# A change to a kernel

A Trainium2 kernel in raw Bass. Each change is traced through the code before it is run; then its result is given, and at the end why.

## The inputs

From the reference program:

~~~python
D_MODEL = 1024
BATCH = 1
SEQ = 1024
DEPTH = 1
DEC_BATCH = 8
DEC_SEQ = 8
PAST_LEN = 2048
PAGE_SIZE = 128
D_ATTN = D_MODEL // 2
D_CONV = D_MODEL - D_ATTN
HEAD_DIM = 64
N_HEADS = D_ATTN // HEAD_DIM
N_KV_HEADS = 2
KV_DIM = N_KV_HEADS * HEAD_DIM
WINDOW = 128
BLOCK = 128
CONV_WIDTH = 31
CONV_GROUPS = 8
MEM_LEN = 256
MEM_HEADS = 4
MEM_HEAD_DIM = D_MODEL // MEM_HEADS
N_GROUPS = 4
EXPERTS_PER_GROUP = 8
N_EXPERTS = N_GROUPS * EXPERTS_PER_GROUP
TOP_K = 2
D_EXPERT = D_MODEL // 4
D_IN = D_ATTN + 2 * KV_DIM + 2 * D_CONV
EPS = 1e-6
NEG_INF = -1e30
kernel_name = 'hymba_swa_conformer_hmoe_step'
~~~

The reference program's inputs, by name, type and shape:

~~~text
x_prompt: float32 [1, 1024, 1024]
x_sample: float32 [8, 8, 1024]
cache_swa_k: float32 [1, 8, 128, 2, 64]
cache_swa_v: float32 [1, 8, 128, 2, 64]
state_conv: float32 [1, 8, 30, 512]
cache_mem_k: float32 [1, 8, 256, 4, 256]
cache_mem_v: float32 [1, 8, 256, 4, 256]
mem_prompt: float32 [1, 256, 1024]
norm_mix_g: float32 [1, 1024]
w_in: float32 [1, 1024, 1792]
q_norm_g: float32 [1, 64]
k_norm_g: float32 [1, 64]
attn_sinks: float32 [1, 8]
conv_dw_w: float32 [1, 31, 512]
conv_dw_b: float32 [1, 512]
conv_ln_g: float32 [1, 512]
conv_ln_b: float32 [1, 512]
w_out: float32 [1, 1024, 1024]
norm_xa_g: float32 [1, 1024]
norm_mem_g: float32 [1, 1024]
w_mq: float32 [1, 1024, 1024]
w_mk: float32 [1, 1024, 1024]
w_mv: float32 [1, 1024, 1024]
mq_norm_g: float32 [1, 256]
mk_norm_g: float32 [1, 256]
w_mo: float32 [1, 1024, 1024]
norm_ffn_g: float32 [1, 1024]
w_router_group: float32 [1, 1024, 4]
b_router_group: float32 [1, 4]
w_router_expert: float32 [1, 1024, 32]
b_router_expert: float32 [1, 32]
w_exp_gate: float32 [1, 32, 1024, 256]
w_exp_up: float32 [1, 32, 1024, 256]
w_exp_down: float32 [1, 32, 256, 1024]
~~~

## The kernel

This version passes the check below. Parts that the changes do not touch are left out, as marked.

~~~python
import numpy as np
import concourse.bass as bass
from concourse import mybir
from contextlib import ExitStack
D = 1024
DC = D // 128
SEQ, DEC_B, DEC_T = 1024, 8, 8
NS = DEC_B * DEC_T
NTOK = SEQ + NS
HEADS, HD, KVH = 8, 64, 2
CONV, TAPS = 512, 31
CC = CONV // 128
# ... lines 13 to 17 left out
NT = 9
# ... lines 19 to 69 left out
def rows_of(s):
    return NS if s == 0 else 128
def build(nc, i, o):
# ... lines 73 to 78 left out
    with ctx:
# ... lines 80 to 85 left out
        G = sb("G", 12800)
        cst = sb("cst", 256)
        ident, meanw = cst[:, 0:128], cst[:, 128:256]
# ... lines 89 to 103 left out
        st = sb("st", 96)
# ... lines 105 to 122 left out
        XR = [view(G, 4096 + 1024 * r, D) for r in range(4)]
        Z = view(G, 8192, D)
        HT = view(G, 9216, DC, 128)
        QN = view(G, 10240, 512)
        QT = view(G, 10752, 4, 128)
        KT = [view(G, 11264 + 128 * r, 128) for r in range(3)]
        VV = [view(G, 11648 + 128 * r, 128) for r in range(3)]
        KN = view(G, 12032, 128)
        TMP = view(G, 12160, 512)
        LND = view(G, 12672, 128)
        S = view(W, RMO, HEADS, 256)
        PT = view(W, RMO + 2048, 2, HEADS, 128)
        PTS = view(W, RMO + 2048, 2, KVH, 4 * NS)
# ... lines 136 to 210 left out
        B = [ctx.enter_context(nc.psum_tensor(f"bank{k}", [128, 512], f32)) for k in range(8)]
# ... lines 212 to 225 left out
        M = {n: sem(n) for n in """c_in memg_in small_in bc_in win_in wout_in wmq_in wmo_in dist_in wr_in skv_in rconst_in
            moved_out vec_tdone vec_ready mhalf_ready mean_eps
            x_sq x_rs z_ready zt_done ht_ready
            mk_done mv_done mk_sq mk_ssq mk_rs mk_normed mkn_ready mv_ready mkt_done mktA_ready mktD_ready mem_out
            pq_done pub_done qn_ready kn_ready v_ready kvu_out
            ub_sig u_ready qT_done uT_done kT_done qT_ready uT_ready kT_ready
            skt_done skt_ready qp2_zero qp2_ready sst_done sst_ready
            sc_done s_ready nm_ready s_exp p_ready ptA_done ptD_done ptA_ready ptD_ready pvA_done pvD_done otA_ready ot2D_ready
# ... lines 234 to 239 left out
        AFTER, ALIAS = {}, {}
        for name, (first, count) in {
            "q2_sq": ("mk_sq", 4),
            "q2_ssq": ("qk_ssq", 2 + 2 * NT),
# ... lines 244 to 247 left out
            "sc2_done": ("sc_done", 4 * NT),
            "s2_exp": ("s_exp", 9 * NT),
            "nm2_ready": ("nm_ready", NT),
            "p2_ready": ("p_ready", NT),
            "pt2A_done": ("ptA_done", 2 * NT - 1),
            "pt2D_done": ("ptD_done", 2 * NT - 1),
            "pt2A_ready": ("ptA_ready", 2 * NT - 1),
            "pt2D_ready": ("ptD_ready", 2 * NT - 1),
            "pv2A_done": ("pvA_done", NT),
            "pv2D_done": ("pvD_done", NT),
            "ot2A_ready": ("otA_ready", NT),
            "mo_done": ("wo_done", 2 * NT),
            "x2_ready": ("x1_ready", 2 * NT),
            "mq_done": ("pq_done", NT),
            "den_ready": ("vec_ready", 3),
            "ln_scaled": ("mktA_ready", 2),
            "qk_ssq": ("mk_ssq", 2),
# ... lines 265 to 301 left out
        x_in, x1_in, x1_out, x2_out = ring("x_in", 4), ring("x1_in", 4), ring("x1_out", 4), ring("x2_out", 4)
# ... lines 303 to 307 left out
            g, j = n // PER_PASS - 1, 3 * (n % PER_PASS - 2)
            return [] if g < 0 or g >= PASSES - 1 or j < 0 else [2 * NT * g + j + c for c in range(3)]
        def bc(ap, n, axis):
            if axis == 2:
                return ap[:, :, None].to_broadcast([ap.shape[0], ap.shape[1], n])
            return ap[:, None, :].to_broadcast([ap.shape[0], n, ap.shape[1]])
        def key_range(s):
            return (0, 192) if s == 0 else (128, 256) if s == 1 else (0, 256)
        def load_expert(eng, e, u, landed):
            if isinstance(e, int):
                g, up, dn = i["w_exp_gate"][0, e], i["w_exp_up"][0, e], i["w_exp_down"][0, e]
            else:
# ... lines 320 to 337 left out
        def _(sp):
# ... lines 339 to 342 left out
            sp.dma_start(XR[0], mem[0:128, :]).then_inc(x_in[0], 16)
# ... lines 344 to 346 left out
            sp.dma_start(XR[1], mem[128:256, :]).then_inc(x_in[1], 16)
# ... lines 348 to 361 left out
            for s in range(2):
                sp.dma_start(XR[s + 2][0:rows_of(s), :], x_rows(s)).then_inc(x_in[s + 2], 16)
# ... lines 364 to 386 left out
            for it in range(NT + 2):
                s1, s3 = it, it - 2
                if s3 >= 0:
                    sp.wait_ge(M["x1_ready"], 2 * s3 + 2)
                    k = (s3 + 2) % 4
                    sp.dma_start(tok_rows(x1_d, s3), XR[k][0:rows_of(s3), :]).then_inc(x1_out[k], 16)
                if 2 <= it + 2 < NT:
# ... lines 394 to 398 left out
                    sp.dma_start(XR[k], x_rows(it + 2)).then_inc(x_in[k], 16)
                if s1 == 0:
                    sp.wait_ge(M["kn_ready"], 1)
                    sp.wait_ge(M["v_ready"], 1)
                    sp.wait_ge(M["u_ready"], 1)
                    for b in range(DEC_B):
                        rows = slice(b * DEC_T, (b + 1) * DEC_T)
                        sp.dma_start(o["swa_k_s"][0, b, 128 - DEC_T:128].rearrange("t h d -> t (h d)"), KN[rows, :]).then_inc(M["kvu_out"], 16)
                        sp.dma_start(o["swa_v_s"][0, b, 128 - DEC_T:128].rearrange("t h d -> t (h d)"), VV[0][rows, :]).then_inc(M["kvu_out"], 16)
                        sp.dma_start(o["conv_s"][0, b, PAST - DEC_T:PAST], U[rows, :]).then_inc(M["kvu_out"], 16)
                if s1 == NT - 1:
                    sp.wait_ge(M["kn_ready"], NT)
                    sp.wait_ge(M["v_ready"], NT)
                    sp.wait_ge(M["u_ready"], NT)
                    sp.dma_start(o["swa_k_p"][0, 0].rearrange("t h d -> t (h d)"), KN).then_inc(M["kvu_out"], 16)
                    sp.dma_start(o["swa_v_p"][0, 0].rearrange("t h d -> t (h d)"), VV[(NT - 1) % 3]).then_inc(M["kvu_out"], 16)
# ... lines 415 to 419 left out
                if s1 == 3:
                    sp.wait_ge(M["pvA_done"], 1)
                    sp.wait_ge(M["pvD_done"], 1)
                    sp.wait_ge(M["s_ready"], 8)
                    load_rows(sp, w_mq, i["w_mq"][0], M["wmq_in"])
                if s3 == 6 or s3 == 7:
                    s = s3 - 6
                    sp.wait_ge(x1_out[s], 32)
                    sp.dma_start(XR[s][0:rows_of(s), :], tok_rows(x1_d, s)).then_inc(x1_in[s], 16)
# ... lines 429 to 435 left out
            for it in range(NT + 2):
# ... lines 437 to 445 left out
                if 2 <= it + 2 < NT:
# ... lines 447 to 449 left out
                    sp.dma_start(XR[k], tok_rows(x1_d, it + 2)).then_inc(x1_in[k], 16)
# ... lines 451 to 458 left out
                if 0 <= s2 < NT:
                    sp.wait_ge(M["x2_ready"], AFTER["x2_ready"] + 2 * s2 + 2)
                    if s2 <= 4:
                        sp.dma_start(tok_rows(x2_d, s2), XR[s2 % 4][0:rows_of(s2), :]).then_inc(x2_out[s2 % 4], 16)
# ... lines 463 to 504 left out
        def _(pool):
# ... lines 506 to 514 left out
            def norm_x(n, rows):
                pool.wait_ge(M["x_sq"], n + 1)
                rsqrt(st[0:rows, n % 2:n % 2 + 1], st[0:rows, 2 + n % 2:3 + n % 2], "x_rs", 1.0 / D)
            norm_x(0, 128)
            pool.wait_ge(M["mk_ssq"], 1)
            rsqrt(st[:, 4:8], st[:, 8:12], "mk_rs", 1.0 / MHD)
            norm_x(1, 128)
# ... lines 522 to 527 stand in the diff
                    n = rows_of(s3)
                    pool.wait_ge(M["lnr_ready"], s3 + 1)
                    rsqrt(st[0:n, 90:91], st[0:n, 91:92], "ln_rs", 1.0)
                if s1 < NT:
# ... lines 532 to 538 stand in the diff
            pool.wait_ge(M["wo_done"], 2 * NT)
            pool.memset(PTP, 0.0).then_inc(M["ptp_zero"], 1)
            for it in range(NT + 2):
                s1, s2, s3 = it, it - 1, it - 2
# ... lines 543 to 550 left out
                if s1 + 1 < NT:
                    norm_x(s1 + NT + 3, rows_of(s1 + 1))
# ... lines 553 to 596 left out
        def _(pe):
            pe.wait_ge(M["c_in"], 16)
            pe.wait_ge(M["memg_in"], 16)
            pe.transpose(B[6][:, 0:8], STAGE[0:8, :], ident[0:8, 0:8]).then_inc(M["vec_tdone"], 1)
            def turn_z(n, rows, banks=(1, 0)):
                pe.wait_ge(M["z_ready"], n + 1)
                if n >= 1:
                    pe.wait_ge(M["ht_ready"], 2 * n)
                for half in range(2):
# ... lines 606 to 608 left out
                    mm.then_inc(M["zt_done"], 1)
# ... lines 610 to 623 left out
            for m in range(2):
                turn_z(m, 128)
                pe.wait_ge(M["ht_ready"], 2 * m + 2)
# ... lines 627 to 635 left out
                if m == 0:
# ... lines 637 to 639 left out
                    for c in range(CC):
                        mm = pe.transpose(B[6][:, 64 + 32 * c:64 + 32 * c + TAPS], DWS[0:TAPS, c * 128:(c + 1) * 128], ident[0:TAPS, 0:TAPS])
# ... lines 642 to 657 left out
                for half in range(2):
                    for c in range(4):
                        k = 4 * half + c
                        mm = pe.transpose(B[6 + half][:, c * 128:(c + 1) * 128], MK_N[:, k // 2, (k % 2) * 128:(k % 2) * 128 + 128], ident)
                    mm.then_inc(M["mkt_done"], 1)
            pe.wait_ge(M["mktA_ready"], 2)
            pe.wait_ge(M["mktD_ready"], 2)
            for it in range(NT + 2):
                s1, s2, s3 = it, it - 1, it - 2
                if s1 < NT:
                    n1 = rows_of(s1)
                    if s1 >= 2:
                        pe.wait_ge(M["ptA_ready"], 2 * (s1 - 1) - (1 if s1 >= 3 else 0))
                        pe.wait_ge(M["ptD_ready"], 2 * (s1 - 1) - (1 if s1 >= 3 else 0))
                    if s1:
                        pe.wait_ge(M["u_ready"], s1)
                    turn_z(s1 + 2, n1, (5, 4) if s1 else (1, 0))
                if 0 <= s2 < NT:
                    n2 = rows_of(s2)
                    pe.wait_ge(M["qn_ready"], s2 + 1)
                    if s2 == 0:
# ... lines 679 to 684 stand in the diff
                    pe.wait_ge(M["u_ready"], s2 + 1)
                    if s2 >= 2:
                        pe.wait_ge(M["ln_scaled"], AFTER["ln_scaled"] + s2 - 1)
# ... lines 688 to 696 stand in the diff
                        for b in range(DEC_B):
                            rows, at = slice(32 * (b % 4), 32 * (b % 4) + 32), 256 * (b // 4)
                            for kv in range(KVH):
                                part = slice(64 * kv, 64 * kv + 64)
                                lhs = QTS[part, b, :, :].rearrange("p j t -> p (j t)")
                                pe.matmul(B[2 + kv][rows, at:at + 128], lhs, SKT[part, b, :], start=True, stop=True)
                                mm = pe.matmul(B[2 + kv][rows, at + 128:at + 192], lhs, KT[0][part, 0:n2], start=True, stop=True)
                                if b == DEC_B - 1:
                                    mm.then_inc(M["sc_done"], 2)
                    else:
                        for j in range(4):
                            for kt in ([0] if s2 >= 2 else []) + [1]:
                                for kv in range(KVH):
                                    part = slice(64 * kv, 64 * kv + 64)
                                    at = 256 * (j % 2) + 128 * kt
                                    mm = pe.matmul(B[2 + 2 * kv + j // 2][:, at:at + 128], QT[part, j, :], KT[(s2 - 1 + kt) % 3][part, :], start=True, stop=True)
                                    if kt and j % 2 == 1:
                                        mm.then_inc(M["sc_done"], 1)
# ... lines 715 to 724 left out
                if s1 < NT:
                    pe.wait_ge(M["ht_ready"], 2 * (s1 + 3))
# ... lines 727 to 730 left out
                    project(B[2], 0, 512, w_in, n1).then_inc(M["pq_done"], 1)
                    if s2 >= 0:
                        pe.wait_ge(M["s_ready"], 8 * s2 + (6 if s2 else 8))
                    project(B[3], 512, 768, w_in, n1).then_inc(M["pkv_done"], 1)
                    if s3 >= 0:
                        ln_variance(s3)
                    project(B[4], 1280, 1792, w_in, n1).then_inc(M["pub_done"], 1)
# ... lines 738 to 741 left out
                    project(B[5], 768, 1280, w_in, n1).then_inc(M["pua_done"], 1)
# ... lines 743 to 756 left out
                if 0 <= s2 < NT:
                    pt = PTS if s2 == 0 else PT
                    kts = [1] if s2 == 1 else [0, 1]
                    seen = 0 if s2 == 0 else 2 * s2 - (1 if s2 >= 2 else 0)
                    pe.wait_ge(M["p_ready"], s2 + 1)
                    if s1 < NT:
                        pe.wait_ge(M["ht_ready"], 2 * (s1 + 3))
                    if s3 >= 1:
                        pe.wait_ge(M["x1_ready"], 2 * s3)
                    for k, kt in enumerate(kts):
                        keys = slice(kt * 128, kt * 128 + (n2 if s2 == 0 and kt else 128))
                        nk = keys.stop - keys.start
                        if k:
                            pe.wait_ge(M["ub_sig"], min(s1 + 1, NT))
                        for h in range(2 if s2 == 0 else 4):
                            src = SS[:, 0, h, keys] if s2 == 0 else S[:, h, keys]
                            mm = pe.transpose(B[4 * k][0:nk, h * 128:(h + 1) * 128], src, ident)
                        mm.then_inc(M["ptA_done"], 1)
                        for h in range(2 if s2 == 0 else 4):
                            src = SS[:, 1, h, keys] if s2 == 0 else S[:, 4 + h, keys]
                            mm = pe.transpose(B[6 if k else 1][0:nk, h * 128:(h + 1) * 128], src, ident)
                        mm.then_inc(M["ptD_done"], 1)
                if 0 <= s3:
                    if s3 == 0:
                        pe.wait_ge(M["wout_in"], 48)
                    pe.wait_ge(M["otA_ready"], s3 + 1)
                    pe.wait_ge(M["ct_ready"], s3 + 1)
                    if 0 <= s2 < NT:
                        pe.wait_ge(M["ptA_ready"], seen + 1)
                        pe.wait_ge(M["ptD_ready"], seen + 1)
                    elif s3 >= 1:
                        pe.wait_ge(M["x1_ready"], 2 * s3)
                    for half in range(2):
                        for c in range(8):
                            lhs = OT[:, c, 0:n3] if c < 4 else CT[:, c - 4, 0:n3]
                            mm = pe.matmul(B[half][0:n3, :], lhs, w_out[:, c, 512 * half:512 * half + 512], start=(c == 0), stop=(c == 7))
                        mm.then_inc(M["wo_done"], 1)
                if 0 <= s2 < NT:
                    pe.wait_ge(M["ptA_ready"], seen + len(kts))
                    pe.wait_ge(M["ptD_ready"], seen + len(kts))
                    halves = [(slice(64 * kv, 64 * kv + 64), kv) for kv in range(KVH)]
                    if s2 == 0:
                        for part, kv in halves:
                            pe.matmul(B[6][part, 0:4 * NS], VV[0][0:n2, part], pt[0:n2, 1, kv, :], start=True, stop=False, skip_group_check=True)
                        for b in range(DEC_B):
                            cols = slice(32 * b, 32 * b + 32)
                            for part, kv in halves:
                                mm = pe.matmul(B[6][part, cols], SV[:, b, part], pt[:, 0, kv, cols], start=False, stop=(b == DEC_B - 1), skip_group_check=True)
                                if b == DEC_B - 1:
                                    mm.then_inc(M["pvD_done" if kv else "pvA_done"], 1)
                    else:
                        for k, kt in enumerate(kts):
                            for part, kv in halves:
                                mm = pe.matmul(B[6][part, :], VV[(s2 - 1 + kt) % 3][:, part], pt[:, kt, 4 * kv:4 * kv + 4, :], start=(k == 0), stop=(kt == 1), skip_group_check=True)
                                if kt == 1:
                                    mm.then_inc(M["pvD_done" if kv else "pvA_done"], 1)
            def turn_memory(b):
                pe.wait_ge(mk_in[b % 2], 16 * (b // 2 + 1))
                for mt in range(2):
                    for half, (got, done) in enumerate((("mkbA_ready", "mkb_tA"), ("mkbD_ready", "mkb_tD"))):
# ... lines 817 to 819 left out
                        for c in range(4):
                            k = 4 * half + c
                            mm = pe.transpose(bank[:, c * 128:(c + 1) * 128], MKB[b % 2][:, mt, k * 128:(k + 1) * 128], ident)
# ... lines 823 to 837 left out
            for it in range(NT + 3):
                s1, s2, s3, s4 = it, it - 1, it - 2, it - 3
                if s1 < NT:
                    n1 = rows_of(s1)
                    if s1 >= 2:
                        pe.wait_ge(M["pt2A_ready"], AFTER["pt2A_ready"] + s1 - 1)
                        pe.wait_ge(M["pt2D_ready"], AFTER["pt2D_ready"] + s1 - 1)
# ... lines 845 to 848 left out
                if 0 <= s2 < NT:
                    n2 = rows_of(s2)
# ... lines 851 to 861 left out
                    if s2 == 0:
                        pe.wait_ge(M["q2T_ready"], AFTER["q2T_ready"] + 2)
                        pe.wait_ge(M["qp2_ready"], DEC_B)
                        pe.wait_ge(M["ht_ready"], 2 * (s1 + NT + 3))
# ... lines 866 to 878 left out
                if s1 < NT:
                    pe.wait_ge(M["ht_ready"], 2 * (s1 + NT + 3))
# ... lines 881 to 885 left out
                    project(B[4], 0, 512, w_mq, n1).then_inc(M["mq_done"], 1)
# ... lines 887 to 893 left out
                if s1 < NT:
                    project(B[5], 512, 1024, w_mq, n1).then_inc(M["mq_done"], 1)
                if 0 <= s2 < NT:
# ... lines 897 to 910 left out
                    pe.wait_ge(M["pt2A_ready"], AFTER["pt2A_ready"] + s2 + 1)
                    pe.wait_ge(M["pt2D_ready"], AFTER["pt2D_ready"] + s2 + 1)
# ... lines 913 to 1047 left out
        def _(act):
            act.wait_ge(M["vec_tdone"], 1)
            act.activation(cvec[:, 0:8], B[6][:, 0:8], ACT.Copy).then_inc(M["vec_ready"], 1)
            def sum_sq(n, rows, src):
                act.activation(JUNK[0:rows, :], src[0:rows, :], ACT.Square, accum_out=st[0:rows, n % 2:n % 2 + 1]).then_inc(M["x_sq"], 1)
            act.wait_ge(x_in[0], 16)
            sum_sq(0, 128, XR[0])
            for m in range(2):
                for half in range(2):
                    act.wait_ge(M["mk_done"], 2 * m + half + 1)
                    if half == 0:
                        act.wait_ge(M["zt_done"], 2 * m + 2)
                    act.activation(Z[:, 512 * half:512 * half + 512], B[2 + half][:, :], ACT.Square).then_inc(M["mk_sq"], 1)
                if m == 0:
                    act.wait_ge(M["vec_tdone"], 2)
                    act.activation(cvec[:, 8:NV], B[6][:, 8:NV], ACT.Copy).then_inc(M["vec_ready"], 1)
                    act.activation(view(dwT, 0, CC, TAPS), B[6][:, 64:192].rearrange("p (c t) -> p c t", c=CC)[:, :, 0:TAPS], ACT.Copy).then_inc(M["vec_ready"], 1)
                act.wait_ge(x_in[m + 1], 16)
                act.wait_ge(M["x_sq"], m + 1)
                sum_sq(m + 1, 128 if m == 0 else rows_of(0), XR[m + 1])
                for half in range(2):
                    act.wait_ge(M["mv_done"], 2 * m + half + 1)
                    act.activation(MV[:, m, 512 * half:512 * half + 512], B[4 + half][:, :], ACT.Copy).then_inc(M["mv_ready"], 1)
                act.wait_ge(M["mkt_done"], 2 * m + 1)
                act.activation(MKT[:, 0:4, m * 128:(m + 1) * 128], B[6][:, :].rearrange("p (c t) -> p c t", c=4), ACT.Copy).then_inc(M["mktA_ready"], 1)
                act.wait_ge(M["mkn_ready"], m + 1)
# ... lines 1074 to 1083 stand in the diff
                    src = B[6][:, :].rearrange("p (j t) -> p j t", j=4)[:, :, 0:n2]
                    if s2 == 0:
                        act.activation(QTS.rearrange("p b j t -> p j b t"), src.rearrange("p j (b t) -> p j b t", t=DEC_T), ACT.Copy, scale=cvec[:, V_GQ:V_GQ + 1]).then_inc(M["qT_ready"], 1)
                    else:
                        act.activation(QT, src, ACT.Copy, scale=cvec[:, V_GQ:V_GQ + 1]).then_inc(M["qT_ready"], 1)
                    act.wait_ge(M["uT_done"], s2 + 1)
                    src = B[7][:, :].rearrange("p (c t) -> p c t", c=CC)
                    if s2 == 0:
                        act.activation(UTS[:, :, :, PAST:PAST + DEC_T], src[:, :, 0:n2].rearrange("p c (b t) -> p c b t", t=DEC_T), ACT.Copy).then_inc(M["uT_ready"], 1)
                    else:
                        act.wait_ge(M["conv_tap"], CC * TAPS * max(s2 - 1, 1))
                        act.wait_ge(M["halo"], s2)
                        act.activation(UT[s2 % 2][:, :, PAST:PAST + 128], src, ACT.Copy).then_inc(M["uT_ready"], 1)
                    act.wait_ge(M["nm_ready"], s2 + 1)
                    c0, c1 = key_range(s2)
                    for h in range(4 if s2 == 0 else HEADS):
                        sh = SS[:, h // 2, h % 2, :] if s2 == 0 else S[:, h, c0:c1]
                        act.activation(sh, sh, ACT.Exp, bias=st[:, 50 + h:51 + h], scale=SCALE,
                                       accum_out=st[:, 58 + h:59 + h]).then_inc(M["s_exp"], 2 if s2 == 0 else 1)
                    nh = 4 if s2 == 0 else HEADS
                    act.activation(st[:, 74:74 + nh], st[:, 66:66 + nh], ACT.Exp).then_inc(M["s_exp"], 1)
                if 0 <= s3:
                    n3 = rows_of(s3)
                    act.wait_ge(M["xc_ready"], s3 + 1)
                    act.activation(TMP[:, 0:CC * n3], Y[s3].rearrange("p c t -> p (c t)"), ACT.Square).then_inc(M["ln_sq"], 1)
# ... lines 1109 to 1122 left out
                if s1 < NT:
                    n1 = rows_of(s1)
# ... lines 1125 to 1129 left out
                    act.activation(U[0:n1, :], B[4][0:n1, :], ACT.Sigmoid).then_inc(M["ub_sig"], 1)
                    if s1 == 0:
                        for half in range(2):
                            act.wait_ge(M["skt_done"], half + 1)
                            act.activation(SKT[:, 4 * half:4 * half + 4, :], B[6 + half][:, :].rearrange("p (b t) -> p b t", b=4), ACT.Copy).then_inc(M["skt_ready"], 1)
                        act.wait_ge(M["mktA_ready"], 2)
                        act.wait_ge(M["mktD_ready"], 2)
                        for g in range(2):
                            act.wait_ge(M["sst_done"], g + 1)
                            for b in range(4):
                                a = act.activation(UTS[:, :, 4 * g + b, 0:PAST],
                                                   B[1 - g][:, :].rearrange("p (c t) -> p c t", c=CC)[:, :, PAST * b:PAST * b + PAST], ACT.Copy)
                            a.then_inc(M["sst_ready"], 1)
                if 0 <= s2 < NT:
                    pt = PTS if s2 == 0 else PT
                    kts = [1] if s2 == 1 else [0, 1]
                    seen = 0 if s2 == 0 else 2 * s2 - (1 if s2 >= 2 else 0)
                    for k, kt in enumerate(kts):
                        nk = n2 if s2 == 0 and kt else 128
                        act.wait_ge(M["ptA_done"], seen + k + 1)
                        if k == 0 and s2 >= 1:
                            act.wait_ge(M["pvD_done"], s2)
                        if s2 == 0:
# ... lines 1153 to 1158 stand in the diff
                    act.wait_ge(M["pkv_done"], AFTER["pkv_done"] + s1 + 1)
                    if s1 >= 1:
                        act.wait_ge(M["kT_done"], s1)
# ... lines 1162 to 1177 stand in the diff
                if 0 <= s2 < NT:
                    act.wait_ge(M["pvA_done"], s2 + 1)
                    act.wait_ge(M["pvD_done"], s2 + 1)
                    if s2 >= 1:
                        act.wait_ge(M["wo_done"], 2 * s2)
                        act.activation(OT, B[6][:, :].rearrange("p (j t) -> p j t", j=4), ACT.Copy).then_inc(M["otA_ready"], 1)
                    else:
                        act.activation(OT[:, :, 0:NS].rearrange("p j (b t) -> p b j t", t=DEC_T),
                                       B[6][:, 0:4 * NS].rearrange("p (b j t) -> p b j t", b=DEC_B, j=4), ACT.Copy).then_inc(M["otA_ready"], 1)
                if it == NT + 1:
                    act.wait_ge(x1_in[0], 16)
                    act.wait_ge(M["ptD_done"], 2 * NT - 1)
                    sum_sq(NT + 2, rows_of(0), XR[0])
            for it in range(NT + 2):
                s1, s2, s3 = it, it - 1, it - 2
                if 0 <= s3:
                    n3 = rows_of(s3)
                    act.wait_ge(M["x2_ready"], AFTER["x2_ready"] + 2 * s3 + 2)
                    act.activation(SQ2[0:n3, :], XR[s3 % 4][0:n3, :], ACT.Square, accum_out=st[0:n3, 40:41]).then_inc(M["z3_sq"], 1)
                if s2 == 0:
                    for b in range(DEC_B):
                        for mt in range(2):
# ... lines 1200 to 1202 left out
                            act.activation(MKTB[b % 2][:, 0:4, mt * 128:(mt + 1) * 128], B[4 if mt == 0 else 0][:, :].rearrange("p (c t) -> p c t", c=4), ACT.Copy).then_inc(M["mkbA_ready"], 1)
                if 0 <= s2 < NT:
                    n2 = rows_of(s2)
# ... lines 1206 to 1208 left out
                    if s2 == 0:
                        for g in range(2):
                            act.activation(S2S[:, g, :], B[2][:, 256 * g:256 * g + 256], ACT.Exp, bias=st[:, 50 + g:51 + g], scale=MSCALE,
                                           accum_out=st[:, 58 + g:59 + g]).then_inc(M["s2_exp"], 2)
                    for h in range(MH if s2 else 0):
                        act.activation(S2[0:n2, h, :], B[2 + h // 2][0:n2, 256 * (h % 2):256 * (h % 2) + 256], ACT.Exp, bias=st[0:n2, 50 + h:51 + h], scale=MSCALE,
                                       accum_out=st[0:n2, 58 + h:59 + h]).then_inc(M["s2_exp"], 1)
# ... lines 1216 to 1218 left out
                    if s2 == 0:
# ... lines 1220 to 1223 left out
                        a.then_inc(M["pt2A_ready"], 1)
                        act.wait_ge(M["oT_done"], 1)
                        dst, src = gather_ot(0)
                        act.activation(dst, src, ACT.Copy).then_inc(M["ot2A_ready"], 1)
                    else:
                        act.activation(PT2[:, 0, :, 0:n2], B[0][:, :].rearrange("p (h t) -> p h t", h=4)[:, :, 0:n2], ACT.Copy).then_inc(M["pt2A_ready"], 1)
                        act.wait_ge(M["pv2A_done"], AFTER["pv2A_done"] + s2)
                        act.wait_ge(M["mo_done"], AFTER["mo_done"] + 2 * s2)
                        act.activation(OT2[:, 0:4, 0:n2], B[6][:, :].rearrange("p (c t) -> p c t", c=4)[:, :, 0:n2], ACT.Copy).then_inc(M["ot2A_ready"], 1)
                if s1 < NT:
                    n1 = rows_of(s1)
                    act.wait_ge(M["zt_done"], 2 * (s1 + NT + 3))
                    for half in range(2):
                        act.wait_ge(M["mq_done"], AFTER["mq_done"] + 2 * s1 + half + 1)
                        act.activation(Z[0:n1, 512 * half:512 * half + 512], B[4 + half][0:n1, :], ACT.Square).then_inc(M["q2_sq"], 1)
                if s1 + 1 < NT:
                    nxt = s1 + 1
                    act.wait_ge(x1_in[nxt % 4], 16 * (nxt // 4 + 1))
                    if s3 >= 0:
                        act.wait_ge(M["z3_sq"], AFTER["z3_sq"] + s3 + 1)
                    act.wait_ge(M["x_sq"], nxt + NT + 2)
                    act.activation(SQ2[0:rows_of(nxt), :], XR[nxt % 4][0:rows_of(nxt), :], ACT.Square,
                                   accum_out=st[0:rows_of(nxt), (nxt + NT + 2) % 2:(nxt + NT + 2) % 2 + 1]).then_inc(M["x_sq"], 1)
# ... lines 1247 to 1249 left out
            def expert_step(n):
# ... lines 1251 to 1254 left out
                act.activation(AT[p], B[4 + p][:, 0:256].rearrange("p (c t) -> p c t", c=2), ACT.Copy).then_inc(M["at_ready"], 1)
# ... lines 1256 to 1258 left out
                act.activation(YB[p][:, 0:512], B[6][:, :], ACT.Copy).then_inc(M["yb_readyA"], 1)
# ... lines 1260 to 1262 left out
            with act.Fori(1, OVER) as n:
                with act.If(total > n):
# ... lines 1265 to 1267 left out
                    act.activation(AT[0], B[4][:, 0:256].rearrange("p (c t) -> p c t", c=2), ACT.Copy).then_inc(M["over_atr"], 1)
                    act.wait_ge(y_out[0], n * 16 + 8 * NE)
                    act.wait_ge(M["over_dn"], AFTER["over_dn"] + n * 2 - 1)
                    act.activation(YB[0][:, 0:512], B[6][:, :], ACT.Copy).then_inc(M["over_yA"], 1)
        @block.vector
        def _(dve):
# ... lines 1274 to 1280 left out
            def norm_z(n, rows, src):
                dve.wait_ge(M["x_rs"], n + 1)
                if n >= 1:
                    dve.wait_ge(M["zt_done"], 2 * n)
                dve.tensor_scalar(Z[0:rows, :], src[0:rows, :], st[0:rows, 2 + n % 2:3 + n % 2], None, ALU.mult).then_inc(M["z_ready"], 1)
            def take_hT(n, rows, v, banks=(1, 0)):
                for half in range(2):
                    dve.wait_ge(M["zt_done"], 2 * n + half + 1)
                    src = B[banks[half]][:, :].rearrange("p (c t) -> p c t", c=4)[:, :, 0:rows]
                    dve.tensor_tensor(HT[:, 4 * half:4 * half + 4, 0:rows], src, gain(v + 4 * half, 4, rows), ALU.mult).then_inc(M["ht_ready"], 1)
            link(dve.memset(LG[:, :], 0.0))
            dve.wait_ge(x_in[0], 16)
            norm_z(0, 128, XR[0])
            for m in range(2):
# ... lines 1295 to 1301 left out
                dve.tensor_reduce(st[:, 4:8], Z.rearrange("p (h d) -> p h d", h=MH), X, ALU.add).then_inc(M["mk_ssq"], 1)
# ... lines 1303 to 1340 left out
            for it in range(NT + 2):
                s1, s2, s3 = it, it - 1, it - 2
                if s1 < NT:
                    n1 = rows_of(s1)
                    if s1 >= 1:
                        dve.wait_ge(M["pua_done"], AFTER["pua_done"] + s1)
# ... lines 1347 to 1359 stand in the diff
                    if s2 == 0:
                        dve.wait_ge(M["skv_in"], 80)
                        link(dve.tensor_tensor(JSINK, sink_bc[:, :].rearrange("p (k j) -> p k j", k=KVH), bc(JROW, KVH, 1), ALU.mult))
# ... lines 1363 to 1368 left out
                    if s2 == 0:
                        for kv in range(KVH):
                            dve.wait_ge(M["sc_done"], 2 * kv + 2)
                            dve.tensor_tensor(SS[:, kv], B[2 + kv][:, :].rearrange("p (g k) -> p g k", g=2)[:, :, 0:192], DIST_S[:, kv], ALU.add).then_inc(M["s_ready"], 4)
                    else:
                        for k, h in enumerate((0, 1, 4, 5, 2, 3, 6, 7)):
                            if k % 2 == 0:
                                dve.wait_ge(M["sc_done"], 4 * s2 + k // 2 + 1)
# ... lines 1377 to 1395 left out
                if 0 <= s2 < NT:
# ... lines 1397 to 1403 left out
                    pt = PTS if s2 == 0 else PT
                    kts = [1] if s2 == 1 else [0, 1]
                    seen = 0 if s2 == 0 else 2 * s2 - (1 if s2 >= 2 else 0)
# ... lines 1407 to 1411 left out
                if 0 <= s3:
                    dve.wait_ge(M["ln_rs"], s3 + 1)
                    dve.tensor_scalar(LND[0:n3, 0:n3], ident[0:n3, 0:n3], st[0:n3, 91:92], float(CONV), ALU.mult, ALU.mult).then_inc(M["ln_diag"], 1)
# ... lines 1415 to 1421 left out
                if 0 <= s3:
                    tmp = TMP[:, 0:CC * n3]
                    dve.wait_ge(M["ln_sig"], s3 + 1)
                    if s3 >= 1:
                        dve.wait_ge(M["wo_done"], 2 * s3)
# ... lines 1427 to 1453 stand in the diff
                    if s1:
                        dve.wait_ge(M["qT_done"], s1)
                    for kv in range(2):
                        a = dve.tensor_tensor(qdst[:, kv], B[2][0:n1, 256 * kv:256 * kv + 256].rearrange("p (j d) -> p j d", j=4),
                                              bc(st[0:n1, 22 + 4 * kv:26 + 4 * kv], HD, 2), ALU.mult)
                    a.then_inc(M["qn_ready"], 1)
                    kdst = KN[0:n1, :].rearrange("p (h d) -> p h d", h=KVH)
                    link(dve.tensor_tensor(kdst, B[3][0:n1, 0:128].rearrange("p (h d) -> p h d", h=KVH), bc(st[0:n1, 30:32], HD, 2), ALU.mult))
                    dve.tensor_tensor(kdst, kdst, bc(gk_bc[0:n1, :], KVH, 1), ALU.mult).then_inc(M["kn_ready"], 1)
                if 0 <= s2 < NT:
                    conv_taps(s2, CUTS[4 if s1 < NT else 3], CUTS[5] if s2 else CC * TAPS)
                if 0 <= s3:
                    xr = XR[(s3 + 2) % 4]
# ... lines 1467 to 1532 left out
            for it in range(NT + 3):
                s1, s2, s3, s4 = it, it - 1, it - 2, it - 3
                if s1 < NT:
                    n1 = rows_of(s1)
                    dve.wait_ge(M["mq_done"], AFTER["mq_done"] + 2 * s1) if s1 else dve.wait_ge(M["pua_done"], AFTER["pua_done"] + NT)
                    take_hT(s1 + NT + 2, n1, V_XA)
                if 0 <= s2 < NT:
                    n2 = rows_of(s2)
# ... lines 1541 to 1559 left out
                if 0 <= s3 < NT:
# ... lines 1561 to 1565 left out
                    dve.tensor_scalar(Z3[0:n3, :], XR[s3 % 4][0:n3, :], st[0:n3, 41:42], None, ALU.mult).then_inc(M["z3_ready"], 1)
# ... lines 1567 to 1599 left out
                        dve.tensor_copy(PT2[:, 1, :, 0:n2], B[1][:, :].rearrange("p (h t) -> p h t", h=4)[:, :, 0:n2]).then_inc(M["pt2D_ready"], 1)
# ... lines 1601 to 1789 left out
~~~

## The check

Each version is built for the chip and then run in the instruction-level simulator with its race detector on. The run must end, and the outputs must be finite and agree with the reference within bounds. A version can fail by a data race, a semaphore race, a deadlock, NaN or inf, wrong values, a read of memory that it has not written, or a refusal by the build. The simulator fills memory that was never written with NaN and refuses most reads of bytes that still belong to an earlier tile. The race detector takes semaphore waits and drains, with what follows from them, as order. Queue order serves between TensorE's matmuls and transposes, except in the row-tile case below; on another engine it does not order a compute instruction's write after an earlier compute instruction's read, whatever the distance. It also counts as data races, when nothing orders them, two engines on one PSUM bank and 32-partition quadrant, reads included; two matmuls from different row tiles of one tiling mode into one bank and quadrant; and two Pool instructions in which different Q7 cores both read or both write the same 16 partitions, the cores being counted from each operand's start partition. A wait on an engine's compute instruction covers its earlier compute instructions. Most reads of SBUF or PSUM bytes last written under another tensor's name are refused, padding included.

## Change 1, to the kernel above

~~~diff
--- before.py
+++ after.py
@@ -522,6 +522,7 @@
             pool.wait_ge(M["mk_ssq"], 2)
             rsqrt(st[:, 4:8], st[:, 8:12], "mk_rs", 1.0 / MHD)
             norm_x(2, rows_of(0))
+            norm_x(3, rows_of(1))
             for it in range(NT + 2):
                 s1, s2, s3 = it, it - 1, it - 2
                 if s3 >= 0:
@@ -532,7 +533,7 @@
                     n = rows_of(s1)
                     pool.wait_ge(M["qk_ssq"], AFTER["qk_ssq"] + 2 * s1 + 2)
                     rsqrt(st[0:n, 12:22], st[0:n, 22:32], "qk_rs", 1.0 / HD)
-                if s1 + 1 < NT:
+                if 0 < s1 and s1 + 1 < NT:
                     norm_x(s1 + 3, rows_of(s1 + 1))
             norm_x(NT + 2, rows_of(0))
             pool.memset(QP2, 0.0).then_inc(M["qp2_zero"], 1)
@@ -679,6 +680,9 @@
                         pe.wait_ge(M["skt_ready"], 2)
                     else:
                         pe.wait_ge(M["otA_ready"], s2)
+                    pe.wait_ge(M["kn_ready"], s2 + 1)
+                    pe.wait_ge(M["v_ready"], s2 + 1)
+                    pe.transpose(B[3][:, 256:256 + n2], KN[0:n2, :], ident[0:n2, 0:n2]).then_inc(M["kT_done"], 1)
                     for j in range(4):
                         mm = pe.transpose(B[6][:, j * 128:j * 128 + n2], QN[0:n2, j * 128:(j + 1) * 128], ident[0:n2, 0:n2])
                     mm.then_inc(M["qT_done"], 1)
@@ -688,9 +692,6 @@
                     for c in range(CC):
                         mm = pe.transpose(B[7][:, c * 128:c * 128 + n2], U[0:n2, c * 128:(c + 1) * 128], ident[0:n2, 0:n2])
                     mm.then_inc(M["uT_done"], 1)
-                    pe.wait_ge(M["kn_ready"], s2 + 1)
-                    pe.wait_ge(M["v_ready"], s2 + 1)
-                    pe.transpose(B[3][:, 256:256 + n2], KN[0:n2, :], ident[0:n2, 0:n2]).then_inc(M["kT_done"], 1)
                     pe.wait_ge(M["qT_ready"], s2 + 1)
                     pe.wait_ge(M["kT_ready"], s2 + 1)
                     if s2 == 0:
@@ -1074,10 +1075,16 @@
                 act.dma_start(o["mem_k"][0, 0, m * 128:(m + 1) * 128].rearrange("t h d -> t (h d)"), MK_N.rearrange("p h d -> p (h d)")).then_inc(M["mem_out"], 16)
                 act.wait_ge(M["mv_ready"], 2 * m + 2)
                 act.dma_start(o["mem_v"][0, 0, m * 128:(m + 1) * 128].rearrange("t h d -> t (h d)"), MV[:, m, :]).then_inc(M["mem_out"], 16)
+            act.wait_ge(x_in[3], 16)
+            sum_sq(3, rows_of(1), XR[3])
             for it in range(NT + 2):
                 s1, s2, s3 = it, it - 1, it - 2
                 if 0 <= s2 < NT:
                     n2 = rows_of(s2)
+                    act.wait_ge(M["kT_done"], s2 + 1)
+                    if s2 >= 2:
+                        act.wait_ge(M["sc_done"], 4 * (s2 - 1))
+                    act.activation(KT[s2 % 3][:, 0:n2], B[3][:, 256:256 + n2], ACT.Copy).then_inc(M["kT_ready"], 1)
                     act.wait_ge(M["qT_done"], s2 + 1)
                     if s2 == 0:
                         act.wait_ge(M["vec_ready"], 3)
@@ -1153,6 +1160,12 @@
                             act.activation(pt[0:nk, kt, 0, :], B[4 * k][0:nk, 0:256], ACT.Copy).then_inc(M["ptA_ready"], 1)
                         else:
                             act.activation(pt[:, kt, 0:4, :], B[4 * k][:, :].rearrange("p (h t) -> p h t", h=4), ACT.Copy).then_inc(M["ptA_ready"], 1)
+                    if len(kts) == 2:
+                        act.wait_ge(M["ptD_done"], seen + 2)
+                        if s2 == 0:
+                            act.activation(pt[0:n2, 1, 1, :], B[6][0:n2, 0:256], ACT.Copy).then_inc(M["ptD_ready"], 1)
+                        else:
+                            act.activation(pt[:, 1, 4:8, :], B[6][:, :].rearrange("p (h t) -> p h t", h=4), ACT.Copy).then_inc(M["ptD_ready"], 1)
                 if s1 < NT:
                     if s1:
                         act.wait_ge(M["qk_rs"], AFTER["qk_rs"] + s1)
@@ -1162,16 +1175,19 @@
                     for h in range(KVH):
                         a = act.activation(KN[0:n1, HD * h:HD * h + HD], B[3][0:n1, HD * h:HD * h + HD], ACT.Square, accum_out=st[0:n1, 20 + h:21 + h])
                     a.then_inc(M["qk_ssq"], 1)
+                    if s1 >= 3:
+                        act.wait_ge(M["pvA_done"], s1 - 1)
+                        act.wait_ge(M["pvD_done"], s1 - 1)
+                    act.activation(VV[s1 % 3][0:n1, :], B[3][0:n1, 128:256], ACT.Copy).then_inc(M["v_ready"], 1)
                     act.wait_ge(M["pq_done"], s1 + 1)
-                    act.wait_ge(M["zt_done"], 2 * (s1 + 3))
                     for h in range(HEADS):
-                        a = act.activation(Z[0:n1, HD * h:HD * h + HD], B[2][0:n1, HD * h:HD * h + HD], ACT.Square, accum_out=st[0:n1, 12 + h:13 + h])
+                        a = act.activation(QN[0:n1, HD * h:HD * h + HD], B[2][0:n1, HD * h:HD * h + HD], ACT.Square, accum_out=st[0:n1, 12 + h:13 + h])
                     a.then_inc(M["qk_ssq"], 1)
                 if s1 < NT:
                     nxt = s1 + 1
                     if s2 >= 0:
                         act.wait_ge(M["ptD_done"], seen + len(kts))
-                    if nxt < NT:
+                    if 0 < s1 and nxt < NT:
                         act.wait_ge(x_in[(nxt + 2) % 4], 16 * ((nxt + 2) // 4 + 1))
                         src = XR[(nxt + 2) % 4]
                         sum_sq(nxt + 2, rows_of(nxt), src)
@@ -1347,13 +1363,11 @@
                     else:
                         dve.wait_ge(M["mv_done"], 4)
                     take_hT(s1 + 2, n1, V_MIX, (5, 4) if s1 else (1, 0))
+                    if s1 == 0:
+                        norm_z(3, rows_of(1), XR[3])
                 if 0 <= s2 < NT:
                     n2 = rows_of(s2)
                     c0, c1 = key_range(s2)
-                    dve.wait_ge(M["kT_done"], s2 + 1)
-                    if s2 >= 2:
-                        dve.wait_ge(M["sc_done"], 4 * (s2 - 1))
-                    dve.tensor_copy(KT[s2 % 3][:, 0:n2], B[3][:, 256:256 + n2]).then_inc(M["kT_ready"], 1)
                 if 1 <= s3:
                     conv_taps(s3, CUTS[5], CC * TAPS)
                 if 0 <= s2 < NT:
@@ -1427,27 +1441,20 @@
                     dve.wait_ge(M["v_act"], CC * (s3 + 1))
                     dve.tensor_tensor(CT[:, :, 0:n3], Y[s3], tmp.rearrange("p (c t) -> p c t", c=CC), ALU.mult).then_inc(M["ct_ready"], 1)
                 if 0 <= s2 < NT:
-                    for k, kt in enumerate(kts):
-                        nk = n2 if s2 == 0 and kt else 128
-                        dve.wait_ge(M["ptD_done"], seen + k + 1)
-                        if k == 0 and s2 >= 1:
-                            dve.wait_ge(M["pvD_done"], s2)
-                        if s2 == 0:
-                            dve.tensor_copy(pt[0:nk, kt, 1, :], B[6 if k else 1][0:nk, 0:256]).then_inc(M["ptD_ready"], 1)
-                        else:
-                            dve.tensor_copy(pt[:, kt, 4:8, :], B[6 if k else 1][:, :].rearrange("p (h t) -> p h t", h=4)).then_inc(M["ptD_ready"], 1)
+                    dve.wait_ge(M["ptD_done"], seen + 1)
+                    if s2 >= 1:
+                        dve.wait_ge(M["pvD_done"], s2)
+                    if s2 == 0:
+                        dve.tensor_copy(pt[:, 0, 1, :], B[1][:, 0:256]).then_inc(M["ptD_ready"], 1)
+                    else:
+                        dve.tensor_copy(pt[:, kts[0], 4:8, :], B[1][:, :].rearrange("p (h t) -> p h t", h=4)).then_inc(M["ptD_ready"], 1)
                 if s1 < NT:
                     dve.wait_ge(M["ub_sig"], s1 + 1)
                     dve.wait_ge(M["pua_done"], AFTER["pua_done"] + s1 + 1)
                     dve.tensor_tensor(U[0:n1, :], B[5][0:n1, :], U[0:n1, :], ALU.mult).then_inc(M["u_ready"], 1)
-                    dve.wait_ge(M["qk_ssq"], AFTER["qk_ssq"] + 2 * s1 + 1)
-                    if s1 >= 3:
-                        dve.wait_ge(M["pvD_done"], s1 - 1)
-                    dve.tensor_copy(VV[s1 % 3][0:n1, :], B[3][0:n1, 128:256]).then_inc(M["v_ready"], 1)
                     if 0 <= s2 < NT:
                         conv_taps(s2, CUTS[3], CUTS[4])
-                    dve.wait_ge(M["qk_ssq"], AFTER["qk_ssq"] + 2 * s1 + 2)
-                    if s1 + 1 < NT:
+                    if 1 <= s1 and s1 + 1 < NT:
                         norm_z(s1 + 3, rows_of(s1 + 1), XR[(s1 + 3) % 4])
                     dve.wait_ge(M["qk_rs"], AFTER["qk_rs"] + s1 + 1)
                     qdst = QN[0:n1, :].rearrange("p (j k d) -> p k j d", j=4, k=2)
~~~

### Trace

1. Hunks in order.
 - Pool: `norm_x(3, ...)` moves ahead of the loop, and the in-loop call starts at s1=1 (st columns 1 and 3, `x_sq`, `x_rs`).
 - PE: the KN transpose into B[3] columns 256 and up now precedes the QN transposes, with its `kn_ready` and `v_ready` waits.
 - ACT: `sum_sq(3)` moves to the prologue. ACT takes over the KT copy (`kT_ready`).
 - ACT: takes the second ptD copy from B[6] (`ptD_ready`).
 - ACT: takes the VV copy (`v_ready`). The q squares go to QN rather than Z, and the `zt_done` wait goes.
 - DVE: `norm_z(3)` runs early at it=0. The KT copy, the VV copy and the second ptD copy leave. Two `qk_ssq` waits go.

2. Early norm of block 1. ACT waits `x_in[3]` at 16; SP issues that load before its loop. Does `sum_sq(3)` overwrite st column 1 while Pool still reads it for `norm_x(1)`? At m=1 ACT waited `zt_done` >= 4. That needs `z_ready` 2, and `norm_z` waits `x_rs` first, so Pool's read is over. For the JUNK rewrite, ACT waited its own `mv_ready` >= 4, whose instruction follows `sum_sq(2)`, so the wait covers that write.
 Pool's write of st column 3 follows `x_sq` 4, which follows the same `zt_done` 4, so DVE's `norm_z(1)` has finished reading the column.

3. Counts. `norm_x` now runs 0, 1, 2, 3, then 4 (s1=1) to 10 (s1=7), then 11. ACT's in-loop sums start at `nxt=2`, that is `sum_sq(4)`, and DVE's `norm_z(4)` comes at it=1. At it=0 DVE's `norm_z(3)` needs `zt_done` >= 6, which `take_hT(2)` has already waited for. PE's `turn_z(3)` at it=1 waits `z_ready` 4. The three sequences agree and no cycle appears here.

4. KT on ACT. PE waits `kn_ready` and `v_ready` at s2+1 before writing B[3] again. These cover DVE's K read and ACT's V read of that bank. ACT's copy waits `kT_done` s2+1, and the score matmuls that rewrite B[3] wait `kT_ready` s2+1. For reuse of KT[s2%3], ACT carries `sc_done` >= 4*(s2-1): at s2=3 that is 8, so blocks 0 to 2 have been scored. DVE lost its `kT_done` wait before rewriting KN, but ACT waits `kT_done` s1 before its own squares into KN, and DVE's write follows `qk_rs`, which follows those squares. Ordered.

5. QN as scratch. ACT's squares overwrite QN at s1. The previous reader, PE's transpose for s2=s1-1, is covered by ACT's `qT_done` s2+1 wait in the same trip. DVE's `qdst` write then waits `qk_rs` s1+1, which Pool raises after `qk_ssq` 2*s1+2, the final square. Earlier users of those G columns may lie partly in left-out lines. Without ACT's write, Z is guarded by `norm_z`'s own `zt_done` wait.

6. VV on ACT. At s1=3, VV[0] was last read for blocks 0 and 1; ACT waits `pvA_done` and `pvD_done` >= 2, which include block 1. Are ACT's and DVE's reads of B[3] apart? DVE's `kdst` read follows `qk_rs`, raised after ACT's second `qk_ssq` increment, and the V copy precedes that increment on ACT; a wait on an engine's later instruction covers it. SP's output DMA of VV[0] must also finish before s1=3; the `kvu_out` wait is in left-out lines.

7. ptD data hazards. ACT reads B[6] after `ptD_done` seen+2, and the PT slots are free because ACT waited `pvD_done` s2 at k=0. PE writes B[6] with PV only after `ptD_ready` seen+len(kts). That total needs both copies, so the final wait is sound. ACT may read PSUM and write SBUF, so the operands are legal.

8. Which increments can meet the intermediate wait? PE, before the output projection, has `pe.wait_ge(M["ptD_ready"], seen + 1)` when s3 >= 0 and 0 <= s2 < NT. Formerly both increments came from DVE in order. Now the first is DVE's and the second is ACT's.
 - it=1: s2=0, s3=-1. This wait is absent; PE waits for 2, the sum of both.
 - it=2: s2=1, kts=[1], seen=2. Only DVE increments, giving 3. The wait for 3 is unambiguous.
 - it=3: s2=2, s3=1, kts=[0,1], seen=2*2-1=3. PE waits `ptD_ready` >= 4. DVE's B[1] copy adds one after `ptD_done` 4; ACT's B[6] copy adds one after `ptD_done` 5.

9. Does anything order ACT's increment after DVE's at it=3? PE issues all four transpose groups before that wait. Between k=0 and k=1 it waits only `ub_sig` >= 4, an ACT increment. ACT's copy waits `ptA_done` and `ptD_done`, both PE's, and `pvD_done` 2 from the previous block. None depends on DVE's B[1] copy. DVE reaches that copy only after its layer norm work and the CT write. So ACT can bring the value to 4 first, or DVE can: either increment can meet one wait.

10. What follows when ACT's comes first? PE goes on to `pe.matmul(B[half]...)`, whose half 1 writes B[1] while DVE may still have to read it. `ct_ready` s3+1 does not help, because DVE raises it before its ptD copy. `otA_ready` s3+1 concerns the earlier block. A PSUM race on B[1] is therefore possible too, but half 0 takes eight matmuls into B[0] first and DVE's copy follows CT directly, so the overlap depends on timing. The ambiguous wait recurs for s2=2 to 8.

11. Weighing. The early norm, the KT, VV and QN moves all close, the VV move with the left-out `kvu_out` wait of step 6. The fault is the split of `ptD_ready` between DVE and ACT with a wait at `seen + 1`, first met at it=3. The unordered increments exist on every schedule, while the B[1] collision is a consequence on some. The forecast is a semaphore race, with a data race on B[1] as the second possibility.

Verdict before the run: it fails with a semaphore race (chance of passing: 4 in 100).

### Result

The version failed with a data race.

~~~text
PsumBankConflict: PSUM bank conflict (core 0): DVE READ(bank5) and the earlier PE WRITE(bank5) both use PSUM bank 5, partitions 0-31, and nothing orders them: the earlier instruction is PE instruction #290 and engine DVE is only synchronized with PE instructions through #269.
Prior Instruction I-1619 :  PE Matmult out=[dt.float32@bank5_set+384:[[512, 128], [1, 128]]] in=[dt.float32@G_set+830592:[[12800, 64], [1, 128]], dt.float32@G_set+830336:[[12800, 64], [1, 128]]] start_tensor_calc=True stop_tensor_calc=True tile_size=(64, 128) tile_position=(64, 0)  update:S[sc_done]++1
Current Instruction I-6714 : DVE TensorTensor wait:S[zt_done]>=9 out=[dt.float32@G_set+9216:[[12800, 128], [1, 512]]] in=[dt.float32@bank5_set:[[512, 128], [1, 512]], dt.float32@cvec_set+8:[[48, 128], [1, 4], [0, 128]]] op=AluOpType.mult  update:S[ht_ready]++1
~~~

## Trying a fix

DVE's wait `zt_done` >= 9 is `take_hT(4)`, half 0, at it=2, reading bank 5. PE's earlier write, at column 384 and tile position (64, 0), is block 1's score matmul with kv=1, j=3. PE turned z into banks 5 and 4 first in that trip. Formerly DVE raised `kT_ready` after `take_hT`; the KT copy's move to ACT left the scores without that order. Bank 4, half 1, is exposed alike, in every trip from it=2 to it=8. PE needs `ht_ready` >= 2 * (s1 + 3) before scoring; waiting there leaves ACT's copy in place. Steps 8 and 9 hold too: ACT's second `ptD_ready` increment can meet PE's wait for seen + 1, so ACT must first wait for DVE's increment.

~~~diff
--- before.py
+++ after.py
@@ -706,4 +706,6 @@
                                     mm.then_inc(M["sc_done"], 2)
                     else:
+                        if s1 < NT:
+                            pe.wait_ge(M["ht_ready"], 2 * (s1 + 3))
                         for j in range(4):
                             for kt in ([0] if s2 >= 2 else []) + [1]:
@@ -1163,4 +1165,5 @@
                     if len(kts) == 2:
                         act.wait_ge(M["ptD_done"], seen + 2)
+                        act.wait_ge(M["ptD_ready"], seen + 1)
                         if s2 == 0:
                             act.activation(pt[0:n2, 1, 1, :], B[6][0:n2, 0:256], ACT.Copy).then_inc(M["ptD_ready"], 1)
~~~

At it=2 the new PE wait is for 10, which `take_hT(4)` reaches with its second half, before any DVE wait on block 1's scores, so no cycle appears. ACT's new wait puts DVE's increment first; DVE's copy needs ACT's layer norm steps, which likely stand earlier in the trip in left-out lines. The remaining risk is scratch sharing QN's columns or another order that DVE's `kT_ready` carried. Passing looks likely. Chance of passing: 82 in 100.

The patched version passed the check.

The pass bears out the missing order between `take_hT` and the scores; the patched version was not run on a chip. The `ptD_ready` hunk was never tested alone. Both hunks cure by adding order. PE waits for DVE's z reads before any score from block 1 on, as it did before change 1, though only the scores in B[4] and B[5] need that order. ACT's B[6] copy now waits for DVE's B[1] copy, also at s2=0, where PE's only wait counts both increments. The forecast on ACT's layer norm steps rested on left-out lines.

## Why change 1 failed

The rule comes from the check: two engines on one PSUM bank and quadrant need an order, reads included. Before change 1 DVE's KT copy followed `take_hT` in its queue, and PE's wait on that copy's `kT_ready` covered the z reads too. PE's other DVE waits before the scores, such as `qn_ready`, `kn_ready` and `u_ready` at 2, are met by the previous trip, and its `ht_ready` wait followed the scores. At it=1 the scores use B[2] and B[3], so it=2 is first.

For the `ptD_ready` hunk the rule is that an increment which a wait did not count is safe when ordered after the wait, or after the increments that it counted. ACT's was neither from s2=2 on.

A chip can be harmed too: by the Trainium skill's PSUM page simultaneous access raises `PSUM_COLLISION` and corrupts reads, and without overlap DVE can still read scores in place of z. Not run on a chip.

The trace in hindsight. Step 4 went wrong. It said "the score matmuls that rewrite B[3] wait `kT_ready` s2+1" and followed only B[3], the KT slots and KN. It assumed `kT_ready` proved nothing beyond the KT copy. For s2>=1 the score line also writes B[4] and B[5], the banks of `take_hT(s1 + 2, n1, V_MIX, (5, 4) if s1 else (1, 0))`. Asking which earlier DVE instructions the old `kT_ready` covered would have shown the loss from printed lines.

Step 4 also miscounted: each block adds 4 to `sc_done`, so 8 at s2=3 proves blocks 0 and 1 scored, not blocks 0 to 2. Of those two only block 0 reads KT[0], since block 1 scores with kt=1 alone, so its finding on the reuse of KT still holds.

Step 6 made a like slip: block 1 has kts=[1] and reads VV[1], so VV[0] was last read for block 0 alone. Its waits for `pvA_done` and `pvD_done` at 2 cover that read.

Step 11 ranked a later event first: the overlap arises at it=2, before the it=3 wait of steps 8 and 9, and its claim that the KT move closes is false. The arithmetic of steps 8 and 9 holds. No run reported that second fault, and the patched version orders ACT's increment after DVE's, so its pass does not show what the check would have said.

To carry over. When a semaphore's increment moves to another engine, list the earlier instructions on the old engine that a wait on it used to cover, and check every PSUM bank and SBUF range that the waiter touches next for an earlier access that has lost its order.
